# A change to a kernel

A Trainium2 kernel in raw Bass. Each change is traced through the code before it is run; then its result is given, and at the end why.

## The inputs

From the reference program:

~~~python
D_MODEL = 1024
BATCH = 1
SEQ = 256
DEPTH = 1
GRID_W = 64
CTX_LEN = 256
N_MIXERS = 2
MIXER_GDN = 0
MIXER_POOL = 1
N_DIRS = 2
GDN_HEADS = 8
GDN_HEAD_DIM = 128
GDN_KEY_DIM = GDN_HEADS * GDN_HEAD_DIM
GDN_VALUE_DIM = GDN_HEADS * GDN_HEAD_DIM
GDN_QKV_DIM = 2 * GDN_KEY_DIM + GDN_VALUE_DIM
GDN_AB_DIM = N_DIRS * 2 * GDN_HEADS
GDN_PROJ_DIM = GDN_QKV_DIM + GDN_VALUE_DIM + GDN_AB_DIM
CONV_W = 5
CHUNK = 64
POOL_WINDOWS = (2, 4, 8, 16)
POOL_GROUPS = len(POOL_WINDOWS)
POOL_GROUP_DIM = D_MODEL // POOL_GROUPS
N_EXPERTS = 16
EC_CAPACITY_FACTOR = 2
D_EXPERT = 2048
N_MOD = 6
RMS_EPS = 1e-6
DEPTH_2 = 2
Q_BLOCK = 128
D_RNN = 1024
N_RNN_BLOCKS = 8
RNN_BLOCK = D_RNN // N_RNN_BLOCKS
CONV_WIDTH = 4
LRU_C = 8.0
N_HEADS = 16
HEAD_DIM = 64
D_ATTN = N_HEADS * HEAD_DIM
D_FF = 2816
EPS = 1e-6
N_BRANCH = 2
OFF_LRU_X = 0
OFF_LRU_G = OFF_LRU_X + D_RNN
OFF_Q = OFF_LRU_G + D_RNN
OFF_K = OFF_Q + D_ATTN
OFF_V = OFF_K + D_ATTN
OFF_F = OFF_V + D_ATTN
def setup_inputs(seed=0):
    out = dict(first_inputs(seed))
    for name, value in second_inputs(seed + 1).items():
        if name != "x":
            out[name + "_2"] = value
    return out
def setup_inputs(seed=0):
    import zlib
    import numpy as np
    out = dict(_drawn_inputs(seed))
    spreads = {}
    factors = {'ctx': 4.091,
     'c_ctx': 8.0,
     'b_mod': 2.801,
     'norm_mix_g': 8.0,
     'norm_ffn_g': 8.0,
     'gdn_o_gain': 8.0,
     'g_ffn1_2': 4.462,
     'g_mix_2': 4.825,
     'b_gate_2': 8.0,
     'conv_b_2': 2.822,
     'b_a_2': 26.841,
     'b_x_2': 8.0,
     'g_q_2': 8.0,
     'g_k_2': 8.0,
     'g_ffn2_2': 5.088}
    for name, (base, spread) in spreads.items():
        noise = np.random.default_rng([zlib.crc32(name.encode()), seed]).standard_normal(out[name].shape)
        drawn = base * np.exp(spread * noise) if base else spread * noise
        out[name] = __import__('jax').numpy.asarray(drawn.astype(out[name].dtype))
    for name, factor in factors.items():
        out[name] = (out[name] * factor).astype(out[name].dtype)
    return out
~~~

## The kernel

This version passes the check below. Parts that the changes do not touch are left out, as marked.

~~~python
import math
from contextlib import ExitStack
import concourse.bass as bass
from concourse import mybir
ALU = mybir.AluOpType
ACT = mybir.ActivationFunctionType
F32 = mybir.dt.float32
AX_X = mybir.AxisListType.X
P = 128
D = 1024
KC = D // P
T = 256
NT = T // P
EPS = 1e-6
HEADS = 8
# ... lines 16 to 18 left out
NR = 6
# ... lines 20 to 29 left out
C_ID = 0
# ... lines 31 to 45 left out
        self.sem = {n: ctx.enter_context(nc.semaphore(f"{stage}_{n}")) for n in per_turn}
        self.made = {n: 0 for n in per_turn}
    def next(self, name):
        self.made[name] += 1
        return self.sem[name]
# ... lines 51 to 58 left out
        self.sem = {n: ctx.enter_context(nc.semaphore(f"{stage}_{n}")) for n in per_turn}
        self.made = {n: 0 for n in per_turn}
    def next(self, name):
        self.made[name] += 1
        return self.sem[name]
    def at(self, turn, name, count=None):
        return self.per[name] * turn + (self.per[name] if count is None else count)
# ... lines 66 to 68 left out
def first_block_mixer(nc, env, ctx, tiles):
    a = env.inputs
    def sb(name, shape):
        return tiles.enter_context(nc.sbuf_tensor(name, shape, F32))
    const = env.const
    ident = const[:, C_ID, :]
    ones = const[:, C_ONES, :]
    ring = env.ring
    ps = env.ps
    hT = env.hT
    modT = env.modT
    vec = env.vec
# ... lines 81 to 98 left out
    wh = ring[:, NR - 1, :].rearrange("p (k j c) -> p k j c", k=KC, j=4)
# ... lines 100 to 104 left out
    zs = sb("z_silu", [P, 2, 2, 2, P])
    att = sb("attT", [P, 2, 2, 2, 2, P])
    A = sb("A_blocks", [P, 2, 16, P])
# ... lines 108 to 117 left out
    oT = space[:, 0:2048].rearrange("p (h t) -> p h t", h=HEADS)
    S, W, vs, vn = (space[:, 2048 + 512 * n:2560 + 512 * n].rearrange("p (x c) -> p x c", x=4) for n in range(4))
    Y = space[:, 4096:6144].rearrange("p (u c) -> p u c", u=16)
    X = space[:, 6144:7168].rearrange("p (u c) -> p u c", u=16)
# ... lines 122 to 127 left out
    G32 = space[:, 2560:2816].rearrange("p (u c) -> p u c", u=8)
# ... lines 129 to 138 left out
    s_w = [ctx.enter_context(nc.semaphore(f"w_head_{n}_loaded")) for n in "qkvz"]
# ... lines 140 to 154 left out
    hd = Turns(nc, ctx, "head", {
        "k_ps": 1, "q_ps": 1, "z_ps": 1, "v_ps": 1, "ktap": 1, "qtap": 1, "vtap": 1, "kconv": 1, "qconv": 1, "vconv": 1, "taps": 9,
        "ksilu": 1, "qsilu": 1, "vsilu": 1, "zsilu": 1, "sq": 2, "Tk_ps": 1, "ktok": 1, "ss_ps": 1, "mod_ps": 1, "mod_row": 1,
        "length": 1, "cself": 3, "cols": 1, "Tv_ps": 1, "bv": 1, "kk_ps": 1, "kq_ps": 1, "rows_ps": 1,
        "arg": 2, "argT": 1, "dec": 2, "decT": 1, "A": 1, "att": 1, "modT": 1})
    pr = Turns(nc, ctx, "pair", {
        "fs": 62, "inverses": 1, "f_low": 2, "r_zero": 1,
        "G32_ps": 1, "G32": 1, "XY32_ps": 1, "XY32_a": 1, "XY32_d": 1, "G64_ps": 1, "G64": 1, "Y64_ps": 1, "Y64_a": 1, "Y64_d": 1,
        "kS_ps": 12, "W": 12, "vn_ps": 16, "vs": 12, "vn": 8, "S_ps": 12, "S": 12, "oq": 2, "oqb": 2, "o_ps": 2, "o": 2, "osum": 4, "omean": 1, "oroot": 1,
        "orec": 2, "og": 2, "ogT_ps": 2, "oT": 2})
    PAIRS = HEADS // 2
    env.mix = pr
    env.oT = oT
# ... lines 168 to 170 left out
    env.mixer_sems = [*rt.sem.values(), *hd.sem.values(), *pr.sem.values(), s_vec, s_x, s_ab, s_mod, *s_w, *s_wo, s_fsw, s_fsr, s_inw, s_xl, s_yl, s_h1, s_hp]
# ... lines 172 to 176 left out
    def blocks_loaded(eng, p, which):
        to, s_in, wide = ((X, s_xl, 2), (Y, s_yl, 4))[which]
        for d in range(2):
            src = fs_out[p, d if which == 0 else 1 - d, 32 * d:32 * d + 32].rearrange("(u b) (i j) -> b i u j", b=4, i=32)
            for b in range(4):
                at = b % wide * 32
# ... lines 183 to 188 stand in the diff
            sp.dma_start(xrow[:, n, :], src[0, (n % 2) * P:(n % 2 + 1) * P, :]).then_inc(s_x, 16)
        sp.dma_start(const[:], a["const"][:, 0:N_SHARED, :]).then_inc(s_vec, 16)
        rows = [("c", 8), ("c_ctx", 8), ("b_mod", 48), ("norm_mix_g", 8), ("norm_ffn_g", 8), ("final_g", 8),
                ("gdn_o_gain", 1)]
        at = 0
# ... lines 194 to 198 left out
        assert at == NV1
        sp.dma_start(vrow[0:120, 1, :], a["gdn_conv_w"][0].rearrange("w (n p) -> (w n) p", p=P)).then_inc(s_vec, 16)
# ... lines 201 to 209 stand in the diff
                    sp.wait_ge(hd.sem[done], hd.at(h - 1, done))
                sp.dma_start(wh[:, :, j, :], w_in[:, :, j * D + h * P:j * D + (h + 1) * P]).then_inc(s_w[j], 16)
                if h == 0 and j == 1:
                    sp.dma_start(wab[:], w_in[:, :, 4096:4128]).then_inc(s_ab, 16)
                    sp.dma_start(alog[:], a["gdn_a_log"].rearrange("o d h -> o (d h)").to_broadcast((P, 16))).then_inc(s_ab, 16)
                    sp.dma_start(dtb[:], a["gdn_dt_bias"].rearrange("o d h -> o (d h)").to_broadcast((P, 16))).then_inc(s_ab, 16)
                    sp.dma_start(masks[:], a["const"][:, N_SHARED:, :]).then_inc(s_ab, 16)
# ... lines 217 to 221 left out
        def blocks_in(p):
            sp.wait_ge(hd.sem["A"], hd.at(2 * p + 1, "A"))
# ... lines 224 to 226 left out
            for b in range(4):
                sp.dma_start(fs_in[p].rearrange("u b i j -> b i u j")[b], A[32 * b:32 * b + 32, p % 2, :, 32 * b:32 * b + 32]).then_inc(s_fsw, 16)
# ... lines 229 to 244 left out
        for n in range(EARLY_MOD):
            env.load(sp, n, w_mod[:, 2 * n:2 * n + 2, 0:2048])
# ... lines 247 to 254 stand in the diff
                blocks_out((h - 3) // 2)
        blocks_in(PAIRS - 1)
        sp.wait_ge(hd.sem["v_ps"], HEADS)
        sp.dma_start(ring[:, NR - 1, :].rearrange("p (k n) -> p k n", k=KC), w_out[:, :, 0:512]).then_inc(s_wo[0], 16)
        sp.wait_ge(hd.sem["mod_ps"], HEADS)
# ... lines 260 to 265 left out
        sp.wait_ge(pr.sem["oT"], pr.at(PAIRS - 1, "oT"))
# ... lines 267 to 272 left out
    def tensor(pe):
        def got(name, h, n=None):
            pe.wait_ge(hd.sem[name], hd.at(h, name, n))
        def gotp(name, p, n=None):
            pe.wait_ge(pr.sem[name], pr.at(p, name, n))
        def scanned(h):
            return h // 2 - 2 if h % 2 == 0 and h >= 4 else None
# ... lines 280 to 314 left out
        for n in range(EARLY_MOD):
            i = nc.tensor.transpose(ps[7][:, n * P:(n + 1) * P], ktok[:, 0, 0, n, :], ident)
        i.then_inc(pre.next("modT_ps"), 1)
# ... lines 318 to 325 stand in the diff
                                     skip_group_check=True)
            return i
        def k_projected(h):
            pe.wait_ge(s_w[1], 16 * (h + 1))
            if h:
                got("kconv", h - 1)
            if scanned(h) is not None:
                gotp("G64", scanned(h))
            project(ps[0][:, :], 1, 0).then_inc(hd.next("k_ps"), 1)
        def q_projected(h):
            pe.wait_ge(s_w[0], 16 * (h + 1))
            if h:
                got("zsilu", h - 1)
            if scanned(h) is not None:
                gotp("Y64_a", scanned(h))
                gotp("Y64_d", scanned(h))
            project(ps[2][:, 0:T], 0, T, waited=(h == 0)).then_inc(hd.next("q_ps"), 1)
        def z_projected(h):
            pe.wait_ge(s_w[3], 16 * (h + 1))
            got("qconv", h)
            for t in range(2):
                for k in range(KC):
# ... lines 348 to 360 stand in the diff
                got("A", h - 1)
            if scanned(h) is not None:
                gotp("oT", scanned(h))
            for t in range(4):
                i = nc.tensor.transpose(ps[3][:, t * P:(t + 1) * P], kT[:, h // 2 % 2, h % 2, t * P:(t + 1) * P], ident)
            i.then_inc(hd.next("Tk_ps"), 1)
        def square_sums(h):
# ... lines 368 to 371 left out
            if scanned(h) is not None:
                gotp("oqb", scanned(h))
# ... lines 374 to 412 left out
        def head(h, between):
# ... lines 414 to 418 left out
            if h == 1:
                decay_rows(0)
                products(0)
                z_projected(1)
                v_projected(1)
                k_tokens(1)
                square_sums(1)
                decay_rows(1)
# ... lines 427 to 444 stand in the diff
                for t in range(4):
                    at = slice((hh * 4 + t) * 32, (hh * 4 + t + 1) * 32)
                    for n, (d, src, dst) in enumerate(((0, 1, 0), (0, 3, 2), (1, 0, 1), (1, 2, 3))):
                        u = unit(d, hh, t)
# ... lines 449 to 461 stand in the diff
                    for d, b in ((0, 0), (0, 2), (1, 1), (1, 3)):
                        u = unit(d, hh, t)
                        nc.tensor.matmul(ps[2][rows32(b), at], X[rows32(b), u, cols32(b % 2)], G32[rows32(b), hh * 4 + t, :],
# ... lines 465 to 475 stand in the diff
            for hh in range(2):
                for t in range(4):
                    at = slice((hh * 4 + t) * 64, (hh * 4 + t + 1) * 64)
                    for d, src, dst in ((0, hi, lo), (1, lo, hi)):
# ... lines 480 to 485 stand in the diff
                    at = slice((hh * 4 + t) * 64, (hh * 4 + t + 1) * 64)
                    for d, half in ((0, lo), (1, hi)):
                        i = nc.tensor.matmul(ps[2][half, at], X[half, unit(d, hh, t), :], G64[half, hh * 4 + t, :], start=True, stop=True, skip_group_check=True)
            i.then_inc(pr.next("Y64_ps"), 1)
        def scan(p):
            hb, par = last_head(p), p % 2
            gotp("Y64_a", p)
            gotp("Y64_d", p)
            got("bv", hb)
            got("att", hb)
            got("modT", hb)
            got("argT", hb)
# ... lines 498 to 500 left out
            for c in range(4):
                if c == 2:
                    got("A", hb)
                for x, (hh, d) in enumerate(CHAINS):
                    t = tile_of(d, c)
                    if c > 0:
                        gotp("S", p, 4 * (c - 1) + x + 1)
                        i = nc.tensor.matmul(ps[4 + x][:, 0:P], kT[:, par, hh, t * P:(t + 1) * P], S[:, x, :], start=True, stop=True, skip_group_check=True)
                        if c >= 2:
                            i = nc.tensor.matmul(ps[4 + x][:, (t - 1) * P:t * P], qT[:, par, hh, (t - 2) * P:(t - 1) * P], S[:, x, :], start=True, stop=True, skip_group_check=True)
                        i.then_inc(pr.next("kS_ps"), 1)
                for x, (hh, d) in enumerate(CHAINS):
# ... lines 513 to 515 left out
                    nc.tensor.matmul(ps[4 + x][:, 0:P], Y[:, unit(d, hh, t), :], W[:, x, :] if c else bv[:, par, hh, d, t, :],
                                     start=True, stop=True, skip_group_check=True).then_inc(pr.next("vn_ps"), 1)
                for x, (hh, d) in enumerate(CHAINS):
                    t = tile_of(d, c)
                    if c < 3:
                        gotp("vs", p, 4 * c + x + 1)
                    if c >= 2:
                        gotp("vn", p, 4 * (c - 2) + x + 1)
# ... lines 524 to 538 stand in the diff
            for k in range(KC):
                i = nc.tensor.matmul(ps[3][:, 0:EXPERTS], modT[:, 0, 24 + k:25 + k].to_broadcast((P, P)), env.wr[:, k, :], start=(k == 0), stop=(k == KC - 1))
            i.then_inc(rt.next("c_ps"), 1)
        def projected_out(heads):
            pe.wait_ge(s_wo[0], 16)
            for m in range(KC):
# ... lines 545 to 547 left out
                for k in heads:
                    i = nc.tensor.matmul(ps[4 + m // 2][:, (m % 2) * T:(m % 2 + 1) * T], w[:, k, (m % 4) * P:(m % 4 + 1) * P], oT[:, k, :],
                                         start=(k == 0 and m % 2 == 0), stop=(k == HEADS - 3), skip_group_check=True)
                if heads[-1] == HEADS - 3:
# ... lines 552 to 561 left out
        nc.tensor.transpose(ps[6][:, 0:P], ktok[:, 1, 0, 0, :], ident).then_inc(pre.next("abT_ps"), 1)
# ... lines 563 to 589 left out
    def scalar(act):
        def got(name, h, n=None):
            act.wait_ge(hd.sem[name], hd.at(h, name, n))
        def gotp(name, p, n=None):
            act.wait_ge(pr.sem[name], pr.at(p, name, n))
# ... lines 595 to 602 left out
        nc.scalar.activation(cact[:, :, 0:2].rearrange("p k c -> p c k"), vec[:, 0:16].rearrange("p (c k) -> p c k", c=2), ACT.Silu).then_inc(pre.next("c_act"), 1)
        act.wait_ge(env.slab_free, EARLY_MOD)
        nc.scalar.activation(ktok[:, 0, 0].rearrange("p t c -> p (t c)"), ps[4][:, :], ACT.Copy).then_inc(pre.next("mod_rows"), 1)
        act.wait_ge(pre.sem["coef"], 1)
        for k in (1, 3, 5, 7):
            act.wait_ge(pre.sem["xnT_ps"], k + 1)
            for c in range(2):
                at = T if c == 0 else 0
                i = nc.scalar.activation(uT[:, k, at:at + T], ps[(2, 1, 0, 3, 5, 6, 1, 0)[k]][:, at:at + T], ACT.Identity, scale=coef[:, c, k:k + 1], bias=modT[:, c, k:k + 1])
            i.then_inc(pre.next("uT_a"), 1)
        def tap(h, name, dst, bank, j, n):
            got(name + "_ps", h)
            w = 96 + 2 * 24 + j * 8 + h
            nc.scalar.activation(dst, ps[bank][:, 0:n], ACT.Copy, scale=vec[:, w:w + 1]).then_inc(hd.next(name + "tap"), 1)
        def mod_rows(h):
# ... lines 618 to 620 left out
            nc.scalar.activation(mrow[:], ps[7][:, P:2 * P], ACT.Copy).then_inc(hd.next("mod_row"), 1)
        def token_keys(h):
            got("Tk_ps", h)
            nc.scalar.activation(ktok[:, h // 2 % 2, h % 2].rearrange("p t c -> p (t c)"), ps[3][:, :], ACT.Copy).then_inc(hd.next("ktok"), 1)
# ... lines 625 to 634 stand in the diff
                first_level(h // 2 - 1)
            got("vconv", h)
            nc.scalar.activation(vT[:, :], vT[:, :], ACT.Silu).then_inc(hd.next("vsilu"), 1)
        def head(h, between):
            par, hh = h // 2 % 2, h % 2
            kt, qt = kT[:, par, hh, :], qT[:, par, hh, :]
            tap(h, "q", qt, 2, 0, T)
            got("qconv", h)
            nc.scalar.activation(qt, qt, ACT.Silu).then_inc(hd.next("qsilu"), 1)
# ... lines 644 to 650 left out
            between()
            got("kconv", h)
# ... lines 653 to 662 stand in the diff
                values(h)
            token_keys(h)
# ... lines 665 to 669 left out
            elif h:
                mod_rows(h)
        def decays(h):
            for d in range(2):
                got("arg", h, d + 1)
                nc.scalar.activation(dec[:, d], dec[:, d], ACT.Exp, scale=-1.0).then_inc(hd.next("dec"), 1)
            got("argT", h)
            nc.scalar.activation(decT[:], decT[:], ACT.Exp).then_inc(hd.next("decT"), 1)
        def first_level(p):
# ... lines 679 to 684 left out
            nc.scalar.activation(G32, ps[0][:, 0:256].rearrange("p (u c) -> p u c", u=8), ACT.Copy, scale=-1.0).then_inc(pr.next("G32"), 1)
        def pair(p):
            hb, par = last_head(p), p % 2
            if p == PAIRS - 1:
                first_level(p)
# ... lines 690 to 696 stand in the diff
                for x, (hh, d) in enumerate(CHAINS):
                    t = tile_of(d, c)
                    gotp("vn_ps", p, 4 * c + x + 1)
                    if c < 3:
                        nc.scalar.activation(vs[:, x, :], ps[4 + x][:, 0:P], ACT.Copy, scale=gtail[:, 2 * p + hh, d, t:t + 1]).then_inc(pr.next("vs"), 1)
                    if c >= 2:
                        nc.scalar.activation(vn[:, x, :], ps[4 + x][:, 0:P], ACT.Copy).then_inc(pr.next("vn"), 1)
                    if c == 3 and d == 0:
                        for n in range(2):
                            i = nc.scalar.activation(o[:, hh, n, :], ps[4 + x][:, (1 + n) * P:(2 + n) * P], ACT.Copy, scale=gexp[:, 2 * p + hh, 0, 2 + n:3 + n])
# ... lines 707 to 710 left out
                    nc.scalar.activation(osq[:], o[:, hh, n, :], ACT.Square, accum_out=ostat[:, 0, 2 * hh + n:2 * hh + n + 1]).then_inc(pr.next("osum"), 1)
                    gotp("osum", p, 2 * hh + n + 1)
# ... lines 713 to 721 stand in the diff
            nc.scalar.activation(beta[:].rearrange("p h d t -> p t d h"), gy[:].rearrange("p t (d a h) -> p t d a h", d=2, a=2)[:, :, :, 1, :], ACT.Sigmoid).then_inc(pre.next("beta"), 1)
            act.wait_ge(pre.sem["gabs"], 1)
            nc.scalar.activation(gl[:], gl[:], ACT.Exp, scale=-1.0).then_inc(pre.next("gneg"), 1)
# ... lines 725 to 727 left out
        def gate_rows():
            act.wait_ge(pre.sem["ab_ps"], 1)
            nc.scalar.activation(ktok[:, 1, 0, 0, :], ps[5][:, 0:P], ACT.Copy).then_inc(pre.next("ab"), 1)
# ... lines 731 to 748 left out
    def vector(dve):
        def got(name, h, n=None):
            dve.wait_ge(hd.sem[name], hd.at(h, name, n))
        def gotp(name, p, n=None):
            dve.wait_ge(pr.sem[name], pr.at(p, name, n))
# ... lines 754 to 758 left out
        nc.vector.tensor_scalar(stat[:, 2, :], stat[:, 0, :], 1.0 / D, EPS, ALU.mult, ALU.add).then_inc(pre.next("mean"), 1)
        dve.wait_ge(pre.sem["vecT_ps"], 1)
        nc.vector.tensor_copy(vec[:, 0:NV1], ps[7][:, 0:NV1])
        nc.vector.tensor_copy(vec[:, 96:216], ps[7][:, 128:248]).then_inc(pre.next("vecT"), 1)
# ... lines 763 to 803 left out
        def unit_cols(h):
            got("length", h)
            par, hh = h // 2 % 2, h % 2
# ... lines 807 to 810 left out
            nc.vector.reciprocal(inv[:, par, hh, :], length[:, par, hh, :]).then_inc(hd.next("cself"), 1)
            got("cself", h, 1)
            nc.vector.tensor_tensor(inv2[:, par, hh, :], inv[:, par, hh, :], inv[:, par, hh, :], ALU.mult).then_inc(hd.next("cself"), 1)
            nc.vector.tensor_tensor(dt(col[:, par, hh, 2, :]), beta[:, h], over_d(inv[:, par, hh, 0:4]), ALU.mult)
            got("cself", h, 2)
            nc.vector.tensor_tensor(dt(col[:, par, hh, 0, :]), beta[:, h], over_d(inv2[:, par, hh, 0:4]), ALU.mult).then_inc(hd.next("cself"), 1)
            got("cself", h, 3)
            nc.vector.tensor_tensor(dt(col[:, par, hh, 1, :]), dt(col[:, par, hh, 0, :]), gexp[:, h], ALU.mult).then_inc(hd.next("cols"), 1)
        def v_rows(h):
            par, hh = h // 2 % 2, h % 2
# ... lines 821 to 835 left out
        def blocks(h):
            par, hh = h // 2 % 2, h % 2
            got("kk_ps", h)
            for d in range(2):
                got("dec", h, d + 1)
                for t in range(4):
                    i = nc.vector.scalar_tensor_tensor(A[:, par, unit(d, hh, t), :], ps[3][:, t * P:(t + 1) * P], col[:, par, hh, 0, 4 * d + t:4 * d + t + 1], dec[:, d, t, :], ALU.mult, ALU.mult)
            i.then_inc(hd.next("A"), 1)
        def products_kept(h):
            par, hh = h // 2 % 2, h % 2
            got("kq_ps", h)
            got("decT", h)
            for d in range(2):
                i = nc.vector.tensor_tensor(att[:, par, hh, d], ps[4][:, 0:T].rearrange("p (t c) -> p t c", t=2), decT[:, d], ALU.mult)
            i.then_inc(hd.next("att"), 1)
        def mod_kept(h):
            got("Tv_ps", h)
            for c in range(2):
                i = nc.vector.tensor_tensor(modT[:, c, 16 + 4 * h:20 + 4 * h], ps[7][:, 0:P].rearrange("p (q r) -> p r q", q=4)[:, c, :], vec[:, 32 + 4 * h:36 + 4 * h], ALU.add)
            i.then_inc(hd.next("modT"), 1)
        def pair(p):
            hb, par = last_head(p), p % 2
# ... lines 858 to 864 stand in the diff
            gotp("G64_ps", p)
            nc.vector.tensor_scalar(G64, ps[0][:, :].rearrange("p (u c) -> p u c", u=8), -1.0, None, ALU.mult).then_inc(pr.next("G64"), 1)
            gotp("Y64_ps", p)
            nc.vector.tensor_copy(Y[64:128, 8:16, 0:64], ps[2][64:128, :].rearrange("p (u c) -> p u c", u=8)).then_inc(pr.next("Y64_d"), 1)
            for c in range(4):
                if c > 0:
                    for x, (hh, d) in enumerate(CHAINS):
                        t = tile_of(d, c)
                        gotp("kS_ps", p, 4 * (c - 1) + x + 1)
                        nc.vector.scalar_tensor_tensor(W[:, x, :], ps[4 + x][:, 0:P], col[:, par, hh, 1, 4 * d + t:4 * d + t + 1], bv[:, par, hh, d, t, :], ALU.mult, ALU.subtract).then_inc(pr.next("W"), 1)
                if c == 3:
                    continue
                for x, (hh, d) in enumerate(CHAINS):
# ... lines 878 to 880 left out
                        nc.vector.tensor_copy(S[:, x, :], ps[4 + x][:, 0:P]).then_inc(pr.next("S"), 1)
                    else:
                        nc.vector.scalar_tensor_tensor(S[:, x, :], S[:, x, :], gtexp[:, 2 * p + hh, d, t:t + 1], ps[4 + x][:, 0:P], ALU.mult, ALU.subtract).then_inc(pr.next("S"), 1)
            for hh in range(2):
                gotp("vn", p, 4 + 2 * hh + 2)
                gotp("oq", p, hh + 1)
# ... lines 887 to 897 stand in the diff
            nc.vector.reciprocal(ostat[:, 2, :], ostat[:, 1, :]).then_inc(pr.next("orec"), 1)
            gotp("orec", p, 1)
            nc.vector.scalar_tensor_tensor(ostat[:, 3, :].rearrange("p (h t) -> p h t", h=2), ostat[:, 2, :].rearrange("p (h t) -> p h t", h=2), float(P) ** -0.5, inv[:, par, :, 4:6], ALU.mult, ALU.mult).then_inc(pr.next("orec"), 1)
            gotp("orec", p, 2)
            for hh in range(2):
                for n in range(2):
                    i = nc.vector.scalar_tensor_tensor(o[:, hh, n, :], o[:, hh, n, :], ostat[:, 3, 2 * hh + n:2 * hh + n + 1], zs[:, par, hh, n, :], ALU.mult, ALU.mult)
                i.then_inc(pr.next("og"), 1)
# ... lines 906 to 950 left out
        nc.vector.tensor_tensor(gtail[:], gtot[:], gcum[:], ALU.subtract).then_inc(pre.next("gtail"), 1)
# ... lines 952 to 956 left out
        for p in range(PAIRS):
# ... lines 958 to 962 left out
            elif p == PAIRS - 2:
# ... lines 964 to 966 left out
                nc.vector.scalar_tensor_tensor(env.mcoef[:], modT[:, 0, 32:40], 1.0, vec[:, 72:80], ALU.add, ALU.mult).then_inc(rt.next("mcoef"), 1)
# ... lines 968 to 1021 left out
def first_block_moe(nc, env, ctx, tiles):
    a = env.inputs
    def sb(name, shape):
        return tiles.enter_context(nc.sbuf_tensor(name, shape, F32))
    const, ring, ps, hT, modT, vec = env.const, env.ring, env.ps, env.hT, env.modT, env.vec
    ident = const[:, C_ID, :]
# ... lines 1028 to 1106 left out
    def tensor(pe):
        pe.wait_ge(env.mix.sem["oT"], env.mix.at(HEADS // 2 - 1, "oT"))
# ... lines 1109 to 1228 left out
    def scalar(act):
        for half in range(2):
            if half:
                act.wait_ge(pre.sem["late_ps"], 1)
                nc.scalar.activation(lgT[:], ps[0][:, 0:T], ACT.Copy).then_inc(pre.next("lgT"), 1)
# ... lines 1234 to 1242 left out
        nc.scalar.activation(rn[:, 1, :], rn[:, 0, :], ACT.Sqrt, scale=1.0 / D, bias=env.eps[:, 0:1]).then_inc(pre.next("m_root"), 1)
# ... lines 1244 to 1246 left out
        for n in range(4):
            nc.scalar.activation(utok[:, n % 2, (n // 2) * 512:(n // 2 + 1) * 512], ps[1 + n][:, :], ACT.Copy, scale=rn[:, 2, n % 2:n % 2 + 1]).then_inc(pre.next("utok_out"), 1)
        act.wait_ge(pre.sem["beat_ps"], EXPERTS)
        nc.scalar.activation(lgT[:], ps[5][:, 0:T], ACT.Copy).then_inc(pre.next("lgT"), 1)
# ... lines 1251 to 1255 left out
        for q in range(EXPERTS):
            act.wait_ge(env.slab_free, freed(q, slabs_through("g", 3) - EARLY_MOD))
            nc.scalar.activation(sg, ps[0][:, :], ACT.Silu).then_inc(ex.next("silu_gate_done"), 1)
            act.wait_ge(ex.sem["gpT_ps"], q + 1)
            nc.scalar.activation(gpT[:], ps[3][:, 256:512], ACT.Copy).then_inc(ex.next("gpT"), 1)
            act.wait_ge(ex.sem["hidT_ps"], q + 1)
            nc.scalar.activation(hidT.rearrange("p c s -> p (c s)"), ps[2][:, :], ACT.Copy).then_inc(ex.next("hidT"), 1)
# ... lines 1263 to 1379 left out
V_FFN, V_MIX, V_BG, V_CW, V_CB, V_BA, V_BX, V_LAM, V_GQ, V_GK, V_BF, NVL = (0, 96), 8, 16, 32, 64, 72, 80, 88, 104, 105, 106, 107
def layer_slab(env, layer, i):
    name, how, at, n = LAYER_PLAN[i]
# ... lines 1383 to 1394 left out
def second_block(nc, env, out, ctx):
    def sb(name, shape):
        return ctx.enter_context(nc.sbuf_tensor(name, shape, F32))
    const, ring, ps, hT, vec = env.const, env.ring, env.ps, env.hT, env.vec
    ident = const[:, C_ID, :]
# ... lines 1400 to 1417 left out
    oT = qn
# ... lines 1419 to 1452 left out
    s_frow = [ctx.enter_context(nc.semaphore(f"forget_rows_loaded{par}")) for par in range(2)]
# ... lines 1454 to 1546 left out
    def sync(sp):
# ... lines 1548 to 1552 left out
        for half in range(2):
            for t, ready in enumerate(("out_rows", "out_rows_a")):
                sp.wait_ge(pre.sem[ready], half + 1)
                sp.dma_start(out[0, t * P:(t + 1) * P, half * 512:(half + 1) * 512], xrow[:, t * D + half * 512:t * D + (half + 1) * 512]).then_inc(s_out, 16)
        sp.wait_ge(s_out, 16 * 2 * NT)
    def tensor(pe):
        for l in range(LAYERS):
# ... lines 1560 to 1786 left out
            def heads_out(p):
# ... lines 1788 to 1795 left out
                i.then_inc(ly.next("o_ps"), 1)
# ... lines 1797 to 1876 left out
            for which in range(2):
                w = take()
                for n in range(8):
# ... lines 1880 to 1888 left out
                    if n % 2 == 1 and n < 7:
                        i.then_inc(ly.next(("ra_ps", "ix_ps")[which]), 1)
# ... lines 1891 to 1956 left out
    def bank_of_run(l, name, b, first_slab, before=0):
# ... lines 1958 to 1964 left out
    def scalar(act):
        act.wait_ge(env.lvecs, 1)
        for l in range(LAYERS):
            vl = vall[:, l, :]
            def first_norm():
                for k in range(KC):
# ... lines 1971 to 1974 left out
                    if k in (3, KC - 1):
                        act.wait_ge(ly.sem["nsq"], k // 2 + 1)
                        nc.scalar.activation(rnx[:, 0:2], sqn[:, k, 0:2], ACT.Copy).then_inc(ly.next("nred"), 1)
                        act.wait_ge(ly.sem["nred"], k // 4 + 1)
                act.wait_ge(ly.sem["nsum_ps"], 1)
                nc.scalar.activation(rnb[:, 0:T], ps[7][:, 0:T], ACT.Sqrt, bias=env.eps[:, 1:2], scale=1.0 / D).then_inc(ly.next("nroot"), 1)
                act.wait_ge(pre.sem["first_sum_ps"], 1)
                nc.scalar.activation(rnx[:], ps[6][:, 0:T], ACT.Sqrt, bias=env.eps[:, 0:1], scale=1.0 / D).then_inc(pre.next("first_root"), 1)
            def norm(n):
                for c in range(4):
                    act.wait_ge(ly.sem["res"], ly.value(l, "res", 4 * (n - 1) + c + 1))
                    if n == 2:
                        dst, src = sqn[:, 2 * c:2 * c + 2, :], hT[:, 2 * c:2 * c + 2, :]
                    else:
                        i, t = QUARTERS[c]
                        dst, src = sqn[:, 4 * i:4 * i + 4, t * P:(t + 1) * P], quarter_of_h(i, t)
                    nc.scalar.activation(dst, src, ACT.Square).then_inc(ly.next("nsq"), 1)
                act.wait_ge(ly.sem["nsum_ps"], ly.value(l, "nsum_ps", n + 1))
                nc.scalar.activation(rnb[:, 0:T], ps[(3, 3, 7)[n]][:, 0:T], ACT.Sqrt, bias=env.eps[:, 0:1], scale=1.0 / D).then_inc(ly.next("nroot"), 1)
            def ffn(n):
                for b in range(2):
                    act.wait_ge(ly.sem["gate_sc"], ly.value(l, "gate_sc", 2 * n + b + 1))
                    nc.scalar.activation(hid[:, 2 * b:2 * b + 2, :], hid[:, 2 * b:2 * b + 2, :], ACT.Silu).then_inc(ly.next("gate_act"), 1)
                for s in range(1, UP):
                    X, Y = (two(ps[3 * (s % 2) + i][:, 0:T]) for i in range(2))
                    def copied(event, dst, src):
                        act.wait_ge(ly.sem["up_ps"], ly.value(l, "up_ps", up_at(n, s, event)))
                        nc.scalar.activation(dst, src, ACT.Copy).then_inc(ly.next("up_copy"), 1)
                    def gate_joined(i, t, event):
                        gate, dst = quarter(s, i, t)
                        if gate:
                            act.wait_ge(ly.sem["joined"], ly.value(l, "joined", joined_at(n, s, event)))
                            nc.scalar.activation(dst, dst, ACT.Silu).then_inc(ly.next("gate_act"), 1)
# ... lines 2008 to 2014 left out
                    gate, dst = quarter(s, 1, 0)
                    if gate:
                        act.wait_ge(env.slab_free, through(l, S_UP[n] + s))
                        nc.scalar.activation(dst, X, ACT.Silu).then_inc(ly.next("gate_act"), 1)
                act.wait_ge(ly.sem["down_ps"], ly.value(l, "down_ps", 6 * n + 1))
                nc.scalar.activation(down_kept[0], ps[BANK[1]][:, :].rearrange("p (m t) -> p m t", m=4), ACT.Copy).then_inc(ly.next("up_copy"), 1)
# ... lines 2021 to 2028 left out
            def qk_root(q):
                act.wait_ge(ly.sem["qk_sum_ps"], ly.value(l, "qk_sum_ps", q + 1))
                nc.scalar.activation(rnb[:, 0:T], ps[4][:, 0:T], ACT.Sqrt, bias=env.eps[:, 0:1], scale=1.0 / HD).then_inc(ly.next("qk_root"), 1)
# ... lines 2032 to 2039 left out
            def qk_copied(q, which):
                made, bank = ((W_P1, 0), (W_P6, 0), (W_P5, 1))[which]
                act.wait_ge(ly.sem["up_ps"], ly.value(l, "up_ps", qk_up_at(q, made)))
                nc.scalar.activation(tail_kept[QK_PAR[q]][which], two(ps[QK_BANKS[q][bank]][:, 0:T]), ACT.Copy).then_inc(ly.next("up_copy"), 1)
# ... lines 2044 to 2052 left out
            def v_copied(s, which):
                dst = tail_kept[s % 2][which]
                made, bank = ((W_P1, 0), (W_P6, 0), (W_P5, 1))[which]
                act.wait_ge(ly.sem["up_ps"], ly.value(l, "up_ps", v_up_at(s, made)))
                nc.scalar.activation(dst.rearrange("p j t -> p (j t)"), ps[V_BANKS[s][bank]][:, 0:T], ACT.Copy).then_inc(ly.next("up_copy"), 1)
            def v_last(s):
                act.wait_ge(env.slab_free, through(l, S_V + s))
                nc.scalar.activation(v_quarter(s, 1, 0), ps[V_BANKS[s][0]][:, 0:T], ACT.Copy).then_inc(ly.next("v_out"), 1)
# ... lines 2061 to 2065 left out
            for n, (f, s, b) in enumerate(((ACT.Abs, 1.0, 0.0), (ACT.Exp, -1.0, 0.0), (ACT.Ln, 1.0, 1.0))):
                src = fg[0:AH, 0, :] if n == 0 else fg[0:AH, 1, :]
                nc.scalar.activation(fg[0:AH, 1, :], src, f, scale=s, bias=b).then_inc(ly.next("f_act"), 1)
# ... lines 2069 to 2091 left out
            def probs_out(p, hh):
                act.wait_ge(ly.sem["pT_ps"], ly.value(l, "pT_ps", 2 * p + hh + 1))
                nc.scalar.activation(pT[hh], ps[6][:, 0:384], ACT.Copy).then_inc(ly.next("pT"), 1)
            def heads_out(p):
                act.wait_ge(ly.sem["o_ps"], ly.value(l, "o_ps", p + 1))
                nc.scalar.activation(oT[:, p, :], ps[7][:, (p % 2) * T:(p % 2 + 1) * T], ACT.Copy).then_inc(ly.next("o_out"), 1)
            def lx_out(b):
                act.wait_ge(ly.sem["joined"], ly.value(l, "joined", mix_joined_at(b // 2, (J_12, J_21)[b % 2])))
                for j in range(2):
                    n = 2 * b + j
                    i = nc.scalar.activation(xr[:, n, :], r[:, n, :], ACT.Identity,
                                             scale=vl[:, V_CW + 24 + n:V_CW + 25 + n], bias=vl[:, V_CB + n:V_CB + n + 1])
# ... lines 2104 to 2107 left out
            def rx_out(which):
                dst, bias, name, dn, s = ((r, V_BA, "ra_ps", "r", S_WA), (ig, V_BX, "ix_ps", "i", S_WX))[which]
# ... lines 2110 to 2115 left out
            def mix_copied(u, which):
                made, bank = ((W_P1, 0), (W_P6, 0), (W_P5, 1))[which]
                act.wait_ge(ly.sem["up_ps"], ly.value(l, "up_ps", mix_up_at(u, made)))
                nc.scalar.activation(tail_kept[u % 2][which], two(ps[MIX_BANKS[u % 2][bank]][:, 0:T]), ACT.Copy).then_inc(ly.next("up_copy"), 1)
# ... lines 2120 to 2173 left out
            for v in range(TAIL):
                p1, u2, p5 = tail_kept[v % 2]
                X, Y = (two(ps[b][:, 0:T]) for b in TAIL_BANKS[v][0:2])
                for made, dst, src in ((W_P1, p1, X), (W_P5, p5, Y), (W_P6, u2, X)):
                    act.wait_ge(ly.sem["up_ps"], ly.value(l, "up_ps", tail_up_at(v, made)))
                    nc.scalar.activation(dst, src, ACT.Copy).then_inc(ly.next("up_copy"), 1)
            norm(2)
            ffn(1)
        for half in range(2):
            act.wait_ge(pre.sem["outT_ps"], half + 1)
            nc.scalar.activation(xrow[:, D + half * 512:D + (half + 1) * 512], ps[2 + half][:, :], ACT.Copy).then_inc(pre.next("out_rows_a"), 1)
    def vector(dve):
        for l in range(LAYERS):
# ... lines 2187 to 2287 left out
            def ffn(n):
# ... lines 2289 to 2291 left out
                for s in range(1, UP):
                    X, Y, Z = (two(ps[3 * (s % 2) + i][:, 0:T]) for i in range(3))
                    p1, u2, p5 = kept[s % 2]
                    def joined(i, t, event, produced, copied, src, own):
                        gate, dst = quarter(s, i, t)
# ... lines 2297 to 2310 left out
                    gate, dst = quarter(s, 1, 0)
# ... lines 2312 to 2414 left out
            def qk_normed(b):
                dve.wait_ge(ly.sem["qk_spread"], ly.value(l, "qk_spread", b // 2 + 1))
                dst, g = (qn, V_GQ) if b < 4 else (kn, V_GK)
# ... lines 2418 to 2683 left out
def build(nc, inputs, out):
    env = Env()
    env.inputs = inputs
    with ExitStack() as ctx:
        env.ctx = ctx
        def sb(name, shape):
            return ctx.enter_context(nc.sbuf_tensor(name, shape, F32))
# ... lines 2691 to 2694 left out
        env.vec = sb("vec_cols", [P, 216])
# ... lines 2696 to 2704 left out
        env.ps = [ctx.enter_context(nc.psum_tensor(f"bank{i}", [P, 512], F32)) for i in range(8)]
# ... lines 2706 to 2777 left out
def kernel(**inputs):
# ... lines 2779 to 2788 left out
    aps["const"] = nc.dram_tensor("in_masks", arrays["in_masks"].shape, _mybir.dt.float32, kind="ExternalInput").ap()
# ... lines 2790 to 2793 left out
~~~

## The check

Each version is built for the chip and then run in the instruction-level simulator with its race detector on. The run must end, and the outputs must be finite and agree with the reference within bounds. A version can fail by a data race, a semaphore race, a deadlock, NaN or inf, wrong values, a read of memory that it has not written, or a refusal by the build. The simulator fills memory that was never written with NaN and refuses most reads of bytes that still belong to an earlier tile.

## Change 1, to the kernel above

~~~diff
--- before.py
+++ after.py
@@ -183,6 +183,13 @@
                 eng.dma_start(to[32 * b:32 * b + 32, 8 * d:8 * d + 8, at:at + 32], src[b]).then_inc(s_in, 16)
     def last_head(p):
         return min(2 * p + 3, HEADS - 1)
+    def ahead(p):
+        return 2 * p + 4 if 2 * p + 4 < HEADS else None
+    VALUES_FIRST = (3, 5)
+    def x_bank(p):
+        return ps[1] if ahead(p) is None else ps[3]
+    def o_bank(hh):
+        return ps[3][:, hh * T:(hh + 1) * T]
     def sync(sp):
         for n in (2, 3, 0, 1):
             src = a["ctx"] if n < 2 else a["x"]
@@ -201,9 +208,9 @@
         w_mod = a["w_mod"][0].rearrange("(k p) n -> p k n", p=P)
         w_in = a["gdn_w_in"][0].rearrange("(k p) n -> p k n", p=P)
         w_out = a["gdn_w_out"][0].rearrange("(k p) n -> p k n", p=P)
-        def head_weights(h):
-            for j in (0, 1, 3, 2):
-                if j == 2 and h > 0 and h % 2 == 0:
+        def head_weights(h, which=(0, 1, 3, 2)):
+            for j in which:
+                if j == which[-1] and h > 0 and h % 2 == 0:
                     blocks_in(h // 2 - 1)
                 if h > 0:
                     done = {0: "q_ps", 1: "k_ps", 2: "v_ps", 3: "z_ps"}[j]
@@ -247,8 +254,14 @@
         head_weights(0)
         mod_slab(0)
         for h in range(1, HEADS):
-            head_weights(h)
+            if h in (4, 6):
+                head_weights(h, (0, 1, 3))
+            else:
+                head_weights(h)
             mod_slab(h)
+            if h in VALUES_FIRST:
+                sp.wait_ge(hd.sem["v_ps"], hd.at(h, "v_ps"))
+                sp.dma_start(wh[:, :, 2, :], w_in[:, :, 2 * D + (h + 1) * P:2 * D + (h + 2) * P]).then_inc(s_w[2], 16)
             if h == 2:
                 sp.dma_start(env.wr, a["moe_w_router"][0].rearrange("(k p) n -> p k n", p=P)).then_inc(s_ab, 16)
             if h % 2 and h >= 3:
@@ -318,8 +331,8 @@
         for k in (6, 7):
             pe.wait_ge(pre.sem["uT_a" if k == 6 else "uT_d"], k - 5)
             xn_transposed(k)
-        def project(out, j, tok0, start=True, waited=False):
-            for k in range(KC):
+        def project(out, j, tok0, start=True, waited=False, chunks=range(KC)):
+            for k in chunks:
                 if waited:
                     pe.wait_ge(pre.sem["uT_a" if k % 2 else "uT_d"], k // 2 + 1)
                 i = nc.tensor.matmul(out, wh[:, k, j, :], uT[:, k, tok0:2 * T], start=(start and k == 0), stop=(k == KC - 1),
@@ -348,13 +361,15 @@
                     i = nc.tensor.matmul(ps[2][:, T + t * P:T + (t + 1) * P], uT[:, k, T + t * P:T + (t + 1) * P], wh[:, k, 3, :],
                                          start=False, stop=(k == KC - 1), skip_group_check=True)
             i.then_inc(hd.next("z_ps"), 1)
-        def v_projected(h):
-            pe.wait_ge(s_w[2], 16 * (h + 1))
-            if h:
-                got("vconv", h - 1)
-            if scanned(h) is not None:
-                gotp("oT", scanned(h))
-            project(ps[1][:, :], 2, 0).then_inc(hd.next("v_ps"), 1)
+        def v_projected(h, chunks=range(KC)):
+            if 0 in chunks:
+                pe.wait_ge(s_w[2], 16 * (h + 1))
+                if h:
+                    got("vconv", h - 1)
+            if len(chunks):
+                i = project(ps[1][:, :], 2, 0, chunks=chunks)
+            if KC - 1 in chunks:
+                i.then_inc(hd.next("v_ps"), 1)
         def k_tokens(h):
             got("ksilu", h)
             if h:
@@ -427,18 +442,29 @@
                 products(1)
             else:
                 decay_rows(h)
-                z_projected(h)
+                if h in VALUES_FIRST:
+                    v_projected(h)
+                else:
+                    z_projected(h)
                 k_tokens(h)
                 square_sums(h)
                 products(h)
-                v_projected(h)
+                if h in VALUES_FIRST:
+                    z_projected(h)
+                elif scanned(h) is None:
+                    v_projected(h)
             mod_late(h)
+        VALUES_WOVEN = ((range(0, 3), range(3, 8), range(0), range(0)), (range(0, 1), range(1, 4), range(4, 6), range(6, 8)))
+        def values_ahead(p, part):
+            if ahead(p) is not None:
+                v_projected(ahead(p), VALUES_WOVEN[p][part])
         def rows32(b):
             return slice(32 * b, 32 * b + 32)
         def cols32(b):
             return slice(32 * b, 32 * b + 32)
         def levels(p):
             hb, par = last_head(p), p % 2
+            values_ahead(p, 0)
             pe.wait_ge(s_yl, 128 * (p + 1))
             got("kconv", hb)
             for hh in range(2):
@@ -449,13 +475,14 @@
                         i = nc.tensor.matmul(ps[0][rows32(dst), at], A[rows32(src), par, u, cols32(dst)], Y[rows32(src), u, cols32(src)],
                                              start=True, stop=True, skip_group_check=True)
             i.then_inc(pr.next("G32_ps"), 1)
+            values_ahead(p, 1)
             gotp("G32", p)
             pe.wait_ge(s_xl, 128 * (p + 1))
             if p == PAIRS - 1:
                 gotp("oT", p - 1)
             got("zsilu", hb)
             got("qconv", hb)
-            got("vconv", hb)
+            got("vconv" if ahead(p) is None else "A", hb)
             for hh in range(2):
                 for t in range(4):
                     at = slice((hh * 4 + t) * 32, (hh * 4 + t + 1) * 32)
@@ -465,11 +492,12 @@
                                          start=True, stop=True, skip_group_check=True)
                     for d, b, dst in ((0, 0, 1), (1, 3, 2)):
                         u = unit(d, hh, t)
-                        i = nc.tensor.matmul(ps[1][rows32(dst), at], G32[rows32(b), hh * 4 + t, :], X[rows32(b), u, cols32(b % 2)],
+                        i = nc.tensor.matmul(x_bank(p)[rows32(dst), at], G32[rows32(b), hh * 4 + t, :], X[rows32(b), u, cols32(b % 2)],
                                              start=True, stop=True, skip_group_check=True)
             i.then_inc(pr.next("XY32_ps"), 1)
             if p < PAIRS - 1:
                 v_tokens(hb)
+            values_ahead(p, 2)
             gotp("XY32_a", p)
             gotp("XY32_d", p)
             lo, hi = slice(0, 64), slice(64, 128)
@@ -480,6 +508,7 @@
                         u = unit(d, hh, t)
                         i = nc.tensor.matmul(ps[0][dst, at], A[src, par, u, dst], Y[src, u, src], start=True, stop=True, skip_group_check=True)
             i.then_inc(pr.next("G64_ps"), 1)
+            values_ahead(p, 3)
             gotp("G64", p)
             for hh in range(2):
                 for t in range(4):
@@ -524,15 +553,15 @@
                     if c < 3:
                         nc.tensor.matmul(ps[4 + x][:, 0:P], ktok[:, par, hh, t, :], vs[:, x, :], start=True, stop=True, skip_group_check=True).then_inc(pr.next("S_ps"), 1)
                     if c >= 2:
-                        i = nc.tensor.matmul(ps[(3, 1)[hh]][:, (t - 2) * P:(t - 1) * P], att[:, par, hh, d, t - 2, :], vn[:, x, :],
-                                             start=(c == 2 and d == 0), stop=True, skip_group_check=True)
+                        i = nc.tensor.matmul(o_bank(hh)[:, (t - 2) * P:(t - 1) * P], att[:, par, hh, d, t - 2, :], vn[:, x, :],
+                                             start=(c == 2 and x == 0), stop=True, skip_group_check=True)
                         if c == 3 and d == 1:
                             i.then_inc(pr.next("o_ps"), 1)
         def outputs(p):
             for hh in range(2):
                 gotp("og", p, hh + 1)
                 for t in range(2):
-                    i = nc.tensor.transpose(ps[(3, 1)[hh]][:, t * P:(t + 1) * P], o[:, hh, t, :], ident)
+                    i = nc.tensor.transpose(o_bank(hh)[:, t * P:(t + 1) * P], o[:, hh, t, :], ident)
                 i.then_inc(pr.next("ogT_ps"), 1)
         def shift_logits():
             pe.wait_ge(s_ab, 16 * 5)
@@ -625,10 +654,17 @@
         def lengths(h):
             got("ss_ps", h)
             nc.scalar.activation(length[:, h // 2 % 2, h % 2, :], ps[7][:, 0:6], ACT.Sqrt, bias=env.eps[:, 0:1]).then_inc(hd.next("length"), 1)
+        def gated(h):
+            if h >= 4:
+                gotp("og", h // 2 - 2)
+            got("z_ps", h)
+            nc.scalar.activation(zs[:, h // 2 % 2, h % 2].rearrange("p t c -> p (t c)"), ps[2][:, T:], ACT.Silu).then_inc(hd.next("zsilu"), 1)
         def values(h):
             if h:
                 got("Tv_ps", h - 1)
             tap(h, "v", vT[:, :], 1, 2, 2 * T)
+            if h in VALUES_FIRST:
+                gated(h)
             if h >= 2:
                 mod_rows(h)
             if h >= 3 and h % 2:
@@ -653,10 +689,8 @@
             nc.scalar.activation(kt, kt, ACT.Silu).then_inc(hd.next("ksilu"), 1)
             got("ksilu", h)
             nc.scalar.activation(sq[:, 0:2 * T], kt, ACT.Square).then_inc(hd.next("sq"), 1)
-            if h >= 4:
-                gotp("og", h // 2 - 2)
-            got("z_ps", h)
-            nc.scalar.activation(zs[:, par, hh].rearrange("p t c -> p (t c)"), ps[2][:, T:], ACT.Silu).then_inc(hd.next("zsilu"), 1)
+            if h not in VALUES_FIRST:
+                gated(h)
             if h == 0:
                 gates()
             if h < 2:
@@ -690,7 +724,7 @@
             gotp("XY32_ps", p)
             for b in (0, 2):
                 nc.scalar.activation(Y[32 * b:32 * b + 32, 0:8, 32 * b + 32:32 * b + 64], ps[2][32 * b:32 * b + 32, 0:256].rearrange("p (u c) -> p u c", u=8), ACT.Copy)
-            nc.scalar.activation(X[64:96, 8:16, 32:64], ps[1][64:96, 0:256].rearrange("p (u c) -> p u c", u=8), ACT.Copy).then_inc(pr.next("XY32_a"), 1)
+            nc.scalar.activation(X[64:96, 8:16, 32:64], x_bank(p)[64:96, 0:256].rearrange("p (u c) -> p u c", u=8), ACT.Copy).then_inc(pr.next("XY32_a"), 1)
             gotp("Y64_ps", p)
             nc.scalar.activation(Y[0:64, 0:8, 64:128], ps[2][0:64, :].rearrange("p (u c) -> p u c", u=8), ACT.Copy).then_inc(pr.next("Y64_a"), 1)
             for c in range(4):
@@ -713,9 +747,9 @@
             gotp("omean", p)
             nc.scalar.activation(ostat[:, 1, :], ostat[:, 1, :], ACT.Sqrt, scale=1.0 / P, bias=env.eps[:, 0:1]).then_inc(pr.next("oroot"), 1)
         def outputs(p):
+            gotp("ogT_ps", p)
             for hh in range(2):
-                gotp("ogT_ps", p, hh + 1)
-                nc.scalar.activation(oT[:, 2 * p + hh, :], ps[(3, 1)[hh]][:, 0:T], ACT.Copy, scale=vec[:, 88:89]).then_inc(pr.next("oT"), 1)
+                nc.scalar.activation(oT[:, 2 * p + hh, :], o_bank(hh), ACT.Copy, scale=vec[:, 88:89]).then_inc(pr.next("oT"), 1)
         def gates():
             act.wait_ge(pre.sem["gate_in"], 1)
             nc.scalar.activation(gl[:], gy[:], ACT.Abs).then_inc(pre.next("gabs"), 1)
@@ -858,7 +892,7 @@
             gotp("XY32_ps", p)
             for b in (1, 3):
                 nc.vector.tensor_copy(Y[32 * b:32 * b + 32, 8:16, 32 * b - 32:32 * b], ps[2][32 * b:32 * b + 32, 0:256].rearrange("p (u c) -> p u c", u=8))
-            nc.vector.tensor_copy(X[32:64, 0:8, 0:32], ps[1][32:64, 0:256].rearrange("p (u c) -> p u c", u=8)).then_inc(pr.next("XY32_d"), 1)
+            nc.vector.tensor_copy(X[32:64, 0:8, 0:32], x_bank(p)[32:64, 0:256].rearrange("p (u c) -> p u c", u=8)).then_inc(pr.next("XY32_d"), 1)
             if p < PAIRS - 1:
                 v_rows(hb)
                 mod_kept(hb)
@@ -887,11 +921,11 @@
                 for n in range(2):
                     i = nc.vector.scalar_tensor_tensor(o[:, hh, n, :], ps[5 + 2 * hh][:, (1 + n) * P:(2 + n) * P], gexp[:, 2 * p + hh, 1, 2 + n:3 + n], o[:, hh, n, :], ALU.mult, ALU.add)
                 i.then_inc(pr.next("oqb"), 1)
+            gotp("o_ps", p)
             for hh in range(2):
                 gotp("oqb", p, hh + 1)
-                gotp("o_ps", p, hh + 1)
                 oh = o[:, hh].rearrange("p t c -> p (t c)")
-                nc.vector.tensor_tensor(oh, oh, ps[(3, 1)[hh]][:, 0:T], ALU.subtract).then_inc(pr.next("o"), 1)
+                nc.vector.tensor_tensor(oh, oh, o_bank(hh), ALU.subtract).then_inc(pr.next("o"), 1)
             gotp("osum", p)
             nc.vector.scalar_tensor_tensor(ostat[:, 1, :].rearrange("p (h t) -> p h t", h=2), ostat[:, 0, :].rearrange("p (h t) -> p h t", h=2), 1.0 / P, inv2[:, par, :, 4:6], ALU.mult, ALU.mult).then_inc(pr.next("omean"), 1)
             gotp("oroot", p)
~~~

### Trace

1. Hunks in order.
 - Helpers: `ahead(p)` = 4, 6, None, None; `x_bank` = ps[3] for p=0,1 and ps[1] for p=2,3; `o_bank` = halves of ps[3].
 - SP: `head_weights(h, which)`; heads 4 and 6 skip j=2, loaded one iteration early after `v_ps` (`s_w[2]`).
 - PE `project`/`v_projected`: chunks; the `oT` wait goes.
 - PE `head`: heads 3 and 5 run v before z; heads 4 and 6 run no v.
 - PE `levels`: four v parts into ps[1]; X into `x_bank`; `vconv` wait becomes `A` for p=0,1.
 - PE `scan`/`outputs`: both heads' o and transposes in ps[3]; start only at x==0.
 - ACT: `gated` split out, moved into `values` for 3 and 5; X copy from `x_bank`; `outputs` waits full `ogT_ps`.
 - DVE: X copy from `x_bank`; full `o_ps` wait ahead of both subtractions.

2. v per head on PE. Heads 0 and 1 are as before, head 2 by `elif scanned(h) is None`, head 3 early, head 4 in `levels(0)`, head 5 early, head 6 in `levels(1)`, head 7 by the `elif`. Each occurs once, and `v_ps` is raised only with `KC - 1 in chunks`. Row 0 of VALUES_WOVEN gives 0-2, 3-7; row 1 gives 0, 1-3, 4-5, 6-7. All eight chunks are covered, and `len(chunks)` guards the empty ranges. For p=2,3 the `ahead` test stops before the missing rows are indexed.

3. `s_w[2]` counts. Head 0 gives 16; h=1,2,3 give 32, 48, 64. At h=3 SP waits `v_ps` 4 and loads head 4: 80. At h=5 `head_weights(5)` waits `v_ps` 5: 96; the extra load waits 6: 112. h=7 waits 7: 128. PE's `16 * (h + 1)` matches throughout, and every overwrite of `wh[:, :, 2, :]` follows the last matmul that read it. Each later load waits for a `v_ps` that itself waited for the previous full count, so two loads cannot mix increments.

4. Can SP and PE block each other? v(4) in `levels(0)` needs a load that needs `v_ps` 4, issued in head 3, before the levels. `mod_slab(3)` precedes that load; its body is not printed, but it also preceded `blocks_out(0)`, which `levels(0)` needs for Y. For h=4 `which[-1]` is 3, so `blocks_in(1)` precedes the z load; its printed wait is A of head 3, from `products(3)`, ahead of z(3). Lines 224-226 are left out. The final `sp.wait_ge(hd.sem["v_ps"], HEADS)` before ring slab NR-1 is overwritten still covers z(7), because 7 is not in VALUES_FIRST and v(7) comes last.

5. Does v in `levels(0)` deadlock with ACT? PE waits `vconv` 3 before `G32_ps`, while ACT's `values(3)` runs tap, `gated(3)`, mod_rows, `first_level(0)`, then waits `vconv`. The tap comes before the G32 wait, so DVE can convolve head 3. `gated(3)` needs `z_ps` 3, issued on PE ahead of `mod_late(3)` and the levels. DVE's conv order is left out, yet `pair(0)` needs `XY32_ps`, which formerly needed `vconv` 3, so the conv already stood before `pair(0)`. Head 5 repeats this; its `og` wait for pair 0 was formerly met earlier in the same head. No cycle shows.

6. PE z after products: does anything on the way need `zsilu`? The printed waiters are `q_projected(h+1)` and `levels`, both later. `q_projected` still waits `zsilu` before rewriting ps[2], and z still waits `qconv`. The zs slot of head 5 is pair 0's, guarded by `gotp("og", h // 2 - 2)`, which moved along inside `gated`.

7. ps[1]. Part 0 waits `vconv` 3, which follows the ACT tap and DVE reads of head 3. Between parts, PE writes ps[0], ps[2] and ps[3], so their clears do not touch ps[1]: the Trainium skill's PSUM page says `first_mm` clears only the bank holding the output. Only k=0 starts the group, and later parts accumulate. The dropped `oT` wait guarded o in ps[1], which no longer lives there. For p=2, X returns to ps[1] after `vconv` 7; for p=3, PE has already waited `XY32_a` and `XY32_d` of p=2.

8. ps[3] as X bank for p=0,1. The previous use is kk of head hb, read by DVE in `blocks`; `got("A", hb)` orders X behind that. X is read by ACT and DVE before `XY32_a`/`XY32_d`, both waited before G64, so scan's o writes come later. Suspicion: `v_tokens(hb)` directly follows X; does it write ps[3]? Its body is left out. `scan` waits `bv`, `att`, `modT`, `argT` before its ps[4..7] chains and holds `A` until c==2 for ps[3], which points to ps[4..7] for the v rows, without proving it.

9. Shared o bank. At c=2, x=0 starts and clears the bits of all four quadrants. tile_of is not printed, but the column index `t - 2` needs t in 2, 3, so with d=0 at t=2 and d=1 at t=3 the chains go to columns 0, 128, 256 and 384. The first writes of x=1,2,3 find clear bits and overwrite; at c=3 the two directions swap tiles and add. Had each head kept its own start, x=2 would have cleared head 0's bits; `x == 0` avoids that.

10. Collisions in ps[3]. DVE's `gotp("o_ps", p)` means both heads' last matmuls are done before either subtraction. PE transposes wait `og`, which DVE raises after `osum` and so after both subtractions. ACT reads only after full `ogT_ps`, so hh=1's transpose cannot meet the hh=0 read. `k_tokens(h)` waits full `oT`, and `levels(3)` waits `oT` of p=2. `shift_logits` also writes ps[3]; its call site is left out, but it carries only an `s_ab` wait and already shared ps[3] with head 0's o, so its place must already clear head 0's use of that bank, and likely head 1's too.

11. Names and operands. `gated`, `x_bank`, `o_bank` and `ahead` are defined in scope. Shapes hold: `o_bank` is [P, 256] against oT's [P, T] and `oh` [P, 256]; X slices keep their partitions. No space grows.

12. Forecast: no printed line gives a fault. The riskiest new access is the X write into ps[3], closed on its near side by `got("A", hb)` and on its far side by the XY32 waits before G64; after it comes the shared o bank, closed by `start=(c == 2 and x == 0)` and the full `o_ps` and `ogT_ps` waits. Left over are the unseen `v_tokens` bank and `shift_logits` position. A pass is the likelier result.

Verdict before the run: it passes the check (chance of passing: 85 in 100).

### Result

The version passed the check. It also gave the right result on a Trainium2 chip.

## Why change 1 passed

A near version failed with a data race:

~~~text
PsumBankConflict: PSUM bank conflict (core 0): DVE READ(bank3) and the earlier PE WRITE(bank3) both use PSUM bank 3, partitions 0-31, and nothing orders them: the earlier instruction is PE instruction #702 and engine DVE is only synchronized with PE instructions through #700.
Prior Instruction I-1891 :  PE Matmult wait:S[pair_vn]>=8 out=[dt.float32@bank3_set+256:[[512, 128], [1, 128]]] in=[dt.float32@slab_ring_set+3968:[[24576, 128], [1, 128]], dt.float32@attT_set+768:[[2048, 128], [1, 128]]] start_tensor_calc=False stop_tensor_calc=True tile_size=(128, 128) tile_position=(0, 0)  update:S[pair_o_ps]++1
[cut]
~~~

From that version to this one:

~~~diff
--- before.py
+++ after.py
@@ -748,6 +748,6 @@
             nc.scalar.activation(ostat[:, 1, :], ostat[:, 1, :], ACT.Sqrt, scale=1.0 / P, bias=env.eps[:, 0:1]).then_inc(pr.next("oroot"), 1)
         def outputs(p):
+            gotp("ogT_ps", p)
             for hh in range(2):
-                gotp("ogT_ps", p, hh + 1)
                 nc.scalar.activation(oT[:, 2 * p + hh, :], o_bank(hh), ACT.Copy, scale=vec[:, 88:89]).then_inc(pr.next("oT"), 1)
         def gates():
@@ -922,7 +922,7 @@
                     i = nc.vector.scalar_tensor_tensor(o[:, hh, n, :], ps[5 + 2 * hh][:, (1 + n) * P:(2 + n) * P], gexp[:, 2 * p + hh, 1, 2 + n:3 + n], o[:, hh, n, :], ALU.mult, ALU.add)
                 i.then_inc(pr.next("oqb"), 1)
+            gotp("o_ps", p)
             for hh in range(2):
                 gotp("oqb", p, hh + 1)
-                gotp("o_ps", p, hh + 1)
                 oh = o[:, hh].rearrange("p t c -> p (t c)")
                 nc.vector.tensor_tensor(oh, oh, o_bank(hh), ALU.subtract).then_inc(pr.next("o"), 1)
~~~

Both heads' outputs now share one bank: `o_bank` returns halves of `ps[3]`. Disjoint columns do not separate engines. The Trainium skill's PSUM page states that two engines in one bank × quadrant at once collide even at disjoint columns, so head 0's read must be ordered behind head 1's write as well.

The near version kept `gotp("o_ps", p, hh + 1)` inside the loop. Its message names PE #702, waiting on pair_vn >= 8, writing bank3+256 and raising pair_o_ps. In `scan` the 8 is `4 * (c - 2) + x + 1` with c=3, x=3 for pair 0: head 1's last matmul, in columns 256 to 383. DVE was synchronized only through #700, likely x=1's matmul, which raised the first `o_ps`. The read is therefore likely head 0's subtraction, on columns 0 to 255.

The passing version puts `gotp("o_ps", p)` before the loop; with two increments per pair, it waits for both heads. `gotp("ogT_ps", p)` before the ACT copies does the same for the transposes: one count would let head 0's copy meet head 1's transpose. That second conflict was not run on its own.

`start=(c == 2 and x == 0)` also matters: a second start in the bank would clear head 0's bits before its c=3 addition (not run).

The trace in hindsight. Right, and for the real cause: step 10 names the full `o_ps` and `ogT_ps` waits as what keeps PE out of bank 3 during the DVE and ACT reads, and step 12 ranks the shared bank among the main risks. Step 7's list of the banks that PE writes between the v parts leaves out `v_tokens(hb)`, which runs between parts 1 and 2 and whose bank is not printed. Step 8 guessed the bank of `v_tokens`, and step 10 the call site of `shift_logits`, both from left-out lines; step 5 rested on an unseen DVE convolution order. The pass shows that no checked conflict or deadlock arose from these, without printing the lines. Step 9's inferred tile order agrees with the message: c=3, x=3 writes column 256, which is t=2 for the second direction.

To carry over. When outputs with separate completion counts are moved into one PSUM bank, check that each reader on another engine is ordered against every write into the bank × quadrant, not just its own columns, and that no later start there clears the bits of an output still to be added to.
